# A change to a kernel

A Trainium2 kernel in Tile for eight cores. Each change is traced through the code before it is run; then its result is given, and at the end why.

## The inputs

From the reference program:

~~~python
D_MODEL = 1024
BATCH = 1
SEQ = 256
DEPTH = 2
GRID_W = 64
CTX_LEN = 256
EPS = 1e-6
N_MOD = 9
MIX_W = D_MODEL
POOL_W = MIX_W // 4
GLA_W = MIX_W // 4
ATT_W = MIX_W // 4
FNET_W = MIX_W - POOL_W - GLA_W - ATT_W
POOL_WINDOWS = (2, 4, 8, 16)
POOL_GW = POOL_W // len(POOL_WINDOWS)
GLA_HEADS = 4
GLA_DV = GLA_W // GLA_HEADS
GLA_DK = GLA_DV // 2
GLA_RANK = 16
GLA_TAU = 16.0
GLA_CHUNK = 64
ATT_HD = 64
ATT_QH = ATT_W // ATT_HD
ATT_KVH = 2
ATT_GROUP = ATT_QH // ATT_KVH
ROPE_FREQS = ATT_HD // 4
ROPE_THETA = 10000.0
Q_BLOCK = 128
FNET_HEADS = 4
FNET_HD = FNET_W // FNET_HEADS
D_FF = 2816
PROJ_SIZES = (POOL_W,
              GLA_HEADS * GLA_DK, GLA_HEADS * GLA_DK, GLA_W, GLA_RANK, GLA_RANK, GLA_W,
              ATT_QH * ATT_HD, ATT_KVH * ATT_HD, ATT_KVH * ATT_HD,
              FNET_W)
D_IN = sum(PROJ_SIZES)
kernel_name = 'hybrid_parallel_group_diffusion_block'
_drawn_inputs = setup_float32
def setup_float32(seed: int = 0) -> dict:
    key = jax.random.key(0)
    ks = jax.random.split(key, 24)
    f32 = jnp.float32
    L, D = DEPTH, D_MODEL
    def nrm(k, shape, s):
        return jax.random.normal(k, shape, f32) * s
    return {
        'x': nrm(ks[0], (BATCH, SEQ, D), 1.0),
        'c': nrm(ks[1], (BATCH, D), 1.0),
        'ctx': nrm(ks[2], (BATCH, CTX_LEN, D), 1.0),
        'c_ctx': nrm(ks[3], (D,), 1.0),
        'w_mod': nrm(ks[4], (L, D, N_MOD * D), 0.5 * D ** -0.5),
        'b_mod': nrm(ks[5], (L, N_MOD * D), 0.01),
        'norm_g': 1.0 + nrm(ks[6], (L, 3, D), 0.02),
        'ffn_wg': nrm(ks[7], (L, 2, D, D_FF), D ** -0.5),
        'ffn_wu': nrm(ks[8], (L, 2, D, D_FF), D ** -0.5),
        'ffn_wd': nrm(ks[9], (L, 2, D_FF, D), D_FF ** -0.5),
        'w_in': nrm(ks[10], (L, D, D_IN), D ** -0.5),
        'w_out': nrm(ks[11], (L, MIX_W, D), MIX_W ** -0.5),
        'pool_w': nrm(ks[12], (L, len(POOL_WINDOWS), POOL_GW, POOL_GW), POOL_GW ** -0.5),
        'pool_scale': 1.0 + nrm(ks[13], (L, POOL_W), 0.1),
        'gla_wa': nrm(ks[14], (L, 2, GLA_RANK, GLA_HEADS * GLA_DK), GLA_RANK ** -0.5),
        'gla_ba': nrm(ks[15], (L, 2, GLA_HEADS * GLA_DK), 0.1),
        'gla_norm': 1.0 + nrm(ks[16], (L, GLA_DV), 0.02),
        'att_qnorm': 1.0 + nrm(ks[17], (L, ATT_HD), 0.02),
        'att_knorm': 1.0 + nrm(ks[18], (L, ATT_HD), 0.02),
        'fnet_w': nrm(ks[19], (L, FNET_W, FNET_W), FNET_W ** -0.5),
        'final_norm': 1.0 + nrm(ks[20], (D,), 0.02),
    }
def setup_float32(seed=0):
    import zlib
    import numpy as np
    out = dict(_drawn_inputs(seed))
    spreads = {}
    factors = {'b_mod': 4.073,
     'norm_g': 5.725,
     'pool_scale': 2.929,
     'gla_ba': 8.0,
     'gla_norm': 8.0,
     'att_qnorm': 8.0,
     'att_knorm': 8.0,
     'final_norm': 2.955}
    for name, (base, spread) in spreads.items():
        noise = np.random.default_rng([zlib.crc32(name.encode()), seed]).standard_normal(out[name].shape)
        drawn = base * np.exp(spread * noise) if base else spread * noise
        out[name] = __import__('jax').numpy.asarray(drawn.astype(out[name].dtype))
    for name, factor in factors.items():
        out[name] = (out[name] * factor).astype(out[name].dtype)
    return out
def setup_inputs():
    return {k: jnp.asarray(v).astype(jnp.bfloat16) for k, v in setup_float32(0).items()}
~~~

## The kernel

This version passes the check below. Parts that the changes do not touch are left out, as marked.

~~~python
import heapq
import ml_dtypes
import numpy as np
from concourse import bass, mybir
from concourse.kernels.custom_comms.mesh import tile_mesh_einops_device
BF = mybir.dt.bfloat16
HF = mybir.dt.float16
HS = 64.0
F32 = mybir.dt.float32
I32 = mybir.dt.int32
ACT = mybir.ActivationFunctionType
ALU = mybir.AluOpType
AX = mybir.AxisListType
GROUPS = [list(range(8))]
EPS = 1e-6
EPS_HI = float(np.float32(EPS).astype(ml_dtypes.bfloat16))
# ... lines 17 to 19 left out
STREAMS = ("C", "L")
# ... lines 21 to 28 left out
def _constants():
    n = np.arange(256)
    d = np.arange(64)
    out = {}
    ang = 2 * np.pi * np.outer(n, n) / 256
    out["cn"] = np.cos(ang) / 16
    out["sn"] = -np.sin(ang) / 16
    angd = 2 * np.pi * np.outer(d, d) / 64
    cd, sd = np.cos(angd) / 8, np.sin(angd) / 8
    out["cds"] = np.stack([np.concatenate([cd[:, q * 32:q * 32 + 32], sd[:, q * 32:q * 32 + 32]], 1) for q in range(2)])
    pools = []
    for w in (2, 4, 8, 16):
        lo = np.clip(n - w // 2, 0, 256)
        hi = np.clip(n + w - w // 2, 0, 256)
        p = ((n[None, :] >= lo[:, None]) & (n[None, :] < hi[:, None])) / (hi - lo)[:, None]
        pools.append((p - np.eye(256)).T)
    out["pool"] = np.stack(pools)
# ... lines 46 to 57 stand in the diff
    dec = np.zeros((128, 4, 3, 128))
    dec[:, 0, 0] = same64 & (j <= i)
    dec[:, 2, 0] = same64 & (j > i)
    dec[:, 1, 0] = same64 & (j >= i)
    dec[:, 3, 0] = same64 & (j < i)
    dec[:, 0, 1] = 1.0 * ((j > a2) & (j <= i)) - 1.0 * ((j > i) & (j <= a2))
    dec[:, 2, 1] = -dec[:, 0, 1]
    dec[:, 1, 1] = 1.0 * ((j >= i) & (j < a2)) - 1.0 * ((j >= a2) & (j < i))
    dec[:, 3, 1] = -dec[:, 1, 1]
    dec[:, 0, 2] = hi & (j > a1) & (j <= i)
    dec[:, 2, 2] = ~hi & (j > i) & (j <= a1)
    dec[:, 1, 2] = ~hi & (j >= i) & (j <= a1)
    dec[:, 3, 2] = hi & (j > a1) & (j < i)
    tot = np.zeros((128, 4))
    tot[:, 0:2] = j // 64 == np.arange(2)[None, :]
    tot[:, 2:4] = j // 64 == 1 - np.arange(2)[None, :]
    out["dec"] = np.concatenate([dec.reshape(128, -1), tot], 1) / 16
    sel = np.zeros((2, 128, 2, 128))
    for q in range(2):
        sel[q, :, q, :] = np.eye(128)
    out["sel"] = sel.reshape(256, 256)
    out["ident"] = np.eye(128)
    half = np.zeros((2, 128, 2))
    half[0, :, 0] = half[1, :, 1] = 1.0
    res = {k: np.ascontiguousarray(v.astype(np.float16 if k in ("dec", "sel") else ml_dtypes.bfloat16)) for k, v in out.items()}
    res["half"] = np.ascontiguousarray(half.reshape(256, 2).astype(np.float32))
    return res
def _constants32():
    tok = np.arange(256)
    freqs = 10000.0 ** (-np.arange(16) / 16)
    ang = np.stack([(tok // 64)[:, None] * freqs, (tok % 64)[:, None] * freqs], 1)
    cos, sin = np.cos(ang), np.sin(ang)
    tc_ = np.stack([cos, cos], 2).reshape(256, 64)
    ts_ = np.stack([-sin, sin], 2).reshape(256, 64)
    rope = np.stack([tc_, ts_], 0).reshape(2, 2, 128, 64).transpose(2, 0, 1, 3)
    vec = np.zeros((128, 8))
    vec[:, 0] = np.where(np.arange(128) < 64, 32 ** -0.5, 1.0)
    vec[:, 1] = EPS
    flat = np.concatenate([rope.reshape(128, -1), vec, np.eye(128)], 1)
    return np.ascontiguousarray(flat.astype(np.float32))
def kernel(tc, ins, outs, dbg=None):
    nc = tc.nc
    pid = nc.sync.partition_id()
    head, half = pid // 2, pid % 2
    consts = {k: nc.inline_tensor(v, name="cst_" + k) for k, v in _constants().items()}
    const32 = nc.inline_tensor(_constants32(), name="cst_f32")
    with tc.sbuf_pool(name="cst", bufs=1) as cp, \
# ... lines 105 to 107 left out
        def const(shape, dt, name):
            return cp.tile(shape, dt, name=name)
        def bank(dt=F32, cols=512, parts=128):
            return pp.tile([parts, cols], dt, name="bank", tag="bank", bufs=8)
        def wtile(shape, name, bufs=2, dt=BF):
            return wp.tile(shape, dt, name=name, tag=name, bufs=bufs)
        def act(shape, dt, name, bufs=1):
            return ap.tile(shape, dt, name=name, tag=name, bufs=bufs)
# ... lines 116 to 118 left out
        stage = const([72, 128], BF, "stage")
        nc.scalar.dma_start(out=stage[0:8, :], in_=ins["c"][0].rearrange("(a b) -> a b", b=128))
        nc.scalar.dma_start(out=stage[8:16, :], in_=ins["c_ctx"][:].rearrange("(a b) -> a b", b=128))
        identb = const([128, 128], BF, "identb")
        nc.scalar.dma_start(out=identb[:], in_=consts["ident"][:])
        xrows = const([64, 1024], BF, "xrows")
        nc.scalar.dma_start(out=xrows[0:32, :], in_=ins["ctx"][0])
        nc.scalar.dma_start(out=xrows[32:64, :], in_=ins["x"][0])
        identh = const([128, 128], HF, "identh")
        nc.gpsimd.tensor_copy(identh[:], identb[:])
        wmods = []
        for l, lo, n in ((0, 0, 3), (0, 3072, 6), (1, 0, 3), (1, 3072, 6)):
            wmods.append([l, lo, n, None])
        def wm_tile(k):
            l, lo, n, _ = wmods[k]
            wmods[k][3] = cp.tile([128, 8, n * 128], BF, name=f"wmod{k}", tag=f"wmod{k % 2}", bufs=1)
# ... lines 135 to 140 left out
        bst = const([72, 2, 128], BF, "bst")
# ... lines 142 to 144 left out
        def mm(*args, **kw):
            last_pe[0] = nc.tensor.matmul(*args, **kw)
            return last_pe[0]
# ... lines 148 to 177 left out
        c32 = const([128, 256 + 8 + 128], F32, "c32")
        nc.gpsimd.dma_start(out=c32[:], in_=const32[:])
        rope = c32[:, 0:256].rearrange("p (s t d) -> p s t d", s=2, t=2)
        vec = c32[:, 256:264]
# ... lines 182 to 184 left out
        def load_mix(l):
            wa = wtile([65, 64], "wa")
            nc.vector.memset(wa[0:64, :], 0.0)
            for dd in range(2):
                ld(out=wa[16 * dd:16 * dd + 16, 32 * dd:32 * dd + 32],
                                  in_=ins["gla_wa"][l, dd, :, bass.ds(head * 32, 32)])
                ld(out=wa[64:65, 32 * dd:32 * dd + 32], in_=ins["gla_ba"][l, dd:dd + 1, bass.ds(head * 32, 32)])
            small = wtile([128, 1], "small")
            nc.vector.memset(small[:], 1.0)
            ld(out=small[0:32, 0:1], in_=ins["gla_norm"][l, bass.ds(half * 32, 32)].unsqueeze(1))
            ld(out=small[64:96, 0:1], in_=ins["pool_scale"][l, bass.ds(pid * 32, 32)].unsqueeze(1))
            bd = wtile([128, 96], "bd")
            nc.vector.memset(bd[:], 0.0)
            ld(out=bd[0:64, 0:32], in_=ins["pool_w"][l].rearrange("h c d -> (h c) d")[bass.ds(head * 64, 64), bass.ds(half * 32, 32)])
# ... lines 199 to 206 left out
            wt = wtile([128, 8, 256], "wt")
            m.update(wc=wc, wt=wt)
            def cols(dst, lo, n):
# ... lines 210 to 228 left out
            wo = wtile([128, 1024], "wo")
# ... lines 230 to 246 left out
        def prep_mix(l):
# ... lines 248 to 253 left out
            for qk in range(2):
                nc.gpsimd.tensor_tensor(tcos[:, :, qk, :], rope[:, 0], gf[:, qk:qk + 1, :].broadcast_to([128, 2, 64]), op=ALU.mult)
                for hb in range(2):
                    src = gf[:, qk, :].rearrange("p (a b f) -> p a b f", a=2, b=2)[:, :, 1 - hb, :]
                    for t in range(2):
                        dst = tsin[:, t, qk, :].rearrange("p (a b f) -> p a b f", a=2, b=2)[:, :, hb, :]
                        sn = rope[:, 1, t].rearrange("p (a b f) -> p a b f", a=2, b=2)[:, :, hb, :]
                        nc.gpsimd.tensor_tensor(dst, sn, src, op=ALU.mult)
            small = wtile([128, 1], "smallf", dt=F32)
# ... lines 263 to 284 left out
                nc.vector.tensor_copy(m["wo"][96:128, 512 * n:512 * n + 512], pw[96:128, :])
# ... lines 286 to 322 left out
        def compute_mod(k):
            l, lo, n, w = wmods[k]
            pm = bank()
            for b in range(n):
                for c in range(8):
                    mm(pm[:, 2 * b:2 * b + 2], w[:, c, 128 * b:128 * b + 128], sc[:, :, c],
                                     start=c == 0, stop=c == 7)
            mine = const([128, 2 * n], F32, f"modmine{k}")
            mine_copy[0] = nc.vector.tensor_copy(mine[:], pm[:, 0:2 * n])
            allm = const([128, 8, 2 * n], F32, f"modall{k}")
            tile_mesh_einops_device(tc, allm[:], mine[:], repeat="R p f -> S p R f", replica_groups=GROUPS, stream="M")
            wmods[k][3] = allm
        def finish_mod(k):
            l, lo, n, allm = wmods[k]
            b0 = lo // 128
            nc.vector.tensor_tensor(mod[l][:, b0:b0 + 8 * n, :], allm[:].rearrange("p r (b s) -> p (r b) s", s=2),
                                    bmod(l)[:, b0:b0 + 8 * n].unsqueeze(2).broadcast_to([128, 8 * n, 2]), op=ALU.add)
        def mods(l, j, s):
            if (l, j, s) not in modd:
                si = STREAMS.index(s)
                m = mod[l]
                a = const([128, 8], F32, f"A{l}{j}{s}")
                nc.vector.scalar_tensor_tensor(a[:], m[:, 24 * j + 8:24 * j + 16, si], 1.0,
                                               gains[:, 16 + 24 * l + 8 * j:24 + 24 * l + 8 * j], op0=ALU.add, op1=ALU.mult)
                sh = const([128, 8], F32, f"S{l}{j}{s}")
                nc.vector.tensor_copy(sh[:], m[:, 24 * j:24 * j + 8, si])
                g = const([128, 8], F32, f"G{l}{j}{s}")
                nc.vector.tensor_scalar(g[:], m[:, 24 * j + 16:24 * j + 24, si], 1.0 if j == 1 else 0.5 * HS, None, op0=ALU.mult)
                modd[l, j, s] = (a, sh, g)
            return modd[l, j, s]
        def all_mods(l, js):
            for j in js:
                for s in STREAMS:
                    mods(l, j, s)
        def bc_t(v8):
            return v8.unsqueeze(2).broadcast_to([128, 8, 32])
        def bc_c(v32):
            return v32.unsqueeze(1).broadcast_to([128, 8, 32])
        def norm_stats(s, T, by_act):
            xs = x[s]
            sq = act([128, 8, 32], BF, "sq" + s)
            nc.scalar.activation(sq[:], xs[:], ACT.Square)
            yield T + 0.4
            ps = bank()
            mm(ps[:, 0:32], ones2[:], epsr[:], start=True, stop=False)
            for c in range(8):
                mm(ps[:, 0:32], onesd[:], sq[:, c, :], start=False, stop=c == 7)
            v = ps[:, 0:32]
            y = act([128, 32], F32, "ny" + s)
            if by_act:
# ... lines 373 to 375 left out
                nc.scalar.activation(y[:], y[:], ACT.Exp, scale=-0.5)
                yield T + 1.4
            else:
# ... lines 379 to 382 left out
                nc.vector.tensor_scalar(y[:].bitcast(I32), h[:], -1.0, 1597463007.0, op0=ALU.mult, op1=ALU.add)
                u, q = act([128, 32], F32, "nu" + s), act([128, 32], F32, "nq" + s)
                yield T + 1.2
                nc.vector.tensor_tensor(u[:], y[:], v, op=ALU.mult)
                yield T + 1.45
                nc.vector.tensor_tensor(u[:], u[:], y[:], op=ALU.mult)
                yield T + 1.7
                nc.vector.tensor_scalar(q[:], u[:], 0.375, -1.25, op0=ALU.mult, op1=ALU.add)
                yield T + 1.95
                nc.vector.tensor_tensor(u[:], u[:], q[:], op=ALU.mult)
                yield T + 2.2
                nc.vector.scalar_tensor_tensor(y[:], u[:], 1.875, y[:], op0=ALU.add, op1=ALU.mult)
                yield T + 2.4
            return y
        def bc_t(v8):
            return v8.unsqueeze(2).broadcast_to([128, 8, 32])
        def bc_c(v32):
            return v32.unsqueeze(1).broadcast_to([128, 8, 32])
        full, got, hids = {}, {}, {}
        def gather(s, h):
            full[s] = act([128, 8, 8, 32], HF, "full" + s)
            tile_mesh_einops_device(tc, full[s][:], h[:], repeat="R p c t -> S p c R t", replica_groups=GROUPS, stream=s)
        def norm_gather(s, l, j, T, by_act):
            a, sh, _ = mods(l, j, s)
            xa = act([128, 8, 32], F32, "xa" + s)
            nc.vector.tensor_tensor(xa[:], x[s][:], bc_t(a[:]), op=ALU.mult)
            r = yield from norm_stats(s, T, by_act)
            nc.vector.tensor_tensor(xa[:], xa[:], bc_c(r[:]), op=ALU.mult)
            yield T + (1.8 if by_act else 2.85)
            h = act([128, 8, 32], HF, "h" + s)
            nc.vector.tensor_tensor(h[:], xa[:], bc_t(sh[:]), op=ALU.add)
            dump(f"h{l}{j}{s}", h)
            gather(s, h)
        def scatter(s, gate, mats, T):
            part = act([128, 8, 8, 32], HF, "part" + s)
            n, early = len(mats), 3
            pds = {}
            def products(oc, ks):
                if oc not in pds:
                    pds[oc] = bank()
                for k in ks:
                    lhs, rhs = mats[k]
                    mm(pds[oc][:, 0:256], lhs(oc), rhs, start=k == 0, stop=k == n - 1)
            for oc in range(early):
                products(oc, range(n - 1))
            yield T + 0.131 * (n - 1) * early
            for oc in range(8):
                products(oc, range(n - 1, n) if oc < early else range(n))
                yield T + 0.131 * ((n - 1) * max(early, oc + 1) + oc + 1)
                src = pds[oc][:, 0:256].rearrange("p (s t) -> p s t", s=8)
                if oc % 3:
                    nc.scalar.activation(part[:, oc, :, :], src, ACT.Copy, scale=gate[:, oc:oc + 1])
                else:
                    nc.vector.tensor_scalar(part[:, oc, :, :], src, gate[:, oc:oc + 1], None, op0=ALU.mult)
            got[s] = act([128, 8, 8, 32], HF, "got" + s)
            tile_mesh_einops_device(tc, got[s][:], part[:],
                                    rearrange="R p c S t -> S p R c t", replica_groups=GROUPS, stream=s)
        def reduce_add(s, T):
            ps = bank()
            for r in range(8):
                mm(ps[:, 0:256], identh[:], got[s][:, r, :, :].rearrange("p c t -> p (c t)"), start=r == 0, stop=r == 7)
            yield T + 1.1
            xs = x[s]
            nc.vector.tensor_tensor(xs[:].rearrange("p c t -> p (c t)"), xs[:].rearrange("p c t -> p (c t)"), ps[:, 0:256], op=ALU.add)
            yield T + 1.5
        def ffn(s, l, j, T):
            wg, wu, wd = ffnw[l, j]
            hid, h = act([128, 3, 256], HF, "hid" + s), full[s]
            for f, (lo, m) in enumerate(FT):
                pg = bank()
                for g, w in ((0, wg), (1, wu)):
                    for c in range(8):
                        mm(pg[0:m, 256 * g:256 * g + 256], w[:, c, lo:lo + m], flat(h, c), start=c == 0, stop=c == 7)
                    yield T + 2.3 * f + 1.15 * g + 1.15
                sg = act([128, 256], F32, "sg" + s)
                nc.scalar.activation(sg[0:m, :], pg[0:m, 0:256], ACT.Silu)
                nc.vector.scalar_tensor_tensor(hid[0:m, f, :], sg[0:m, :], 1.0 / HS, pg[0:m, 256:512], op0=ALU.mult, op1=ALU.mult)
            yield T + 7.1
            gate = mods(l, 0 if j == 0 else 2, s)[2]
            yield from scatter(s, gate, [(lambda oc, f=f, m=m: wd[0:m, f, 128 * oc:128 * oc + 128], hid[0:m, f, :])
                                         for f, (lo, m) in enumerate(FT)], T + 7.1)
            R = T + (12.0 if (s, l, j) == ("L", 1, 0) else 13.4)
            yield R
            yield from reduce_add(s, R)
            dump(f"x{l}{'ac'[j]}{s}", x[s])
        def flat(h, c):
# ... lines 469 to 475 stand in the diff
            ld(out=big["dec"][:], in_=consts["dec"][:])
            yield
            ld(out=big["mask"][:], in_=consts["mask"][:])
            ld(out=big["sel"][:], in_=consts["sel"][bass.ds(half * 128, 128), :])
            ld(out=big["half"][:], in_=consts["half"][bass.ds(half * 128, 128), :])
            yield
            ld(out=big["cn"][:], in_=consts["cn"][:].rearrange("(t p) n -> p t n", p=128))
            ld(out=big["sn"][:], in_=consts["sn"][:].rearrange("(t p) n -> p t n", p=128))
            ld(out=big["pool"][:], in_=consts["pool"][:].rearrange("h a b -> (h a) b")[bass.ds(head * 256, 256), :]
                              .rearrange("(t p) n -> p t n", p=128))
            yield
        rTs = {s: const([65, 256], HF, "rT" + s) for s in STREAMS}
        for s in STREAMS:
            nc.vector.memset(rTs[s][64:65, :], 1.0)
# ... lines 490 to 498 stand in the diff
            m = mixw[l]
            wc, wt, h = m["wc"], m["wt"], full[s]
            lat = s == "L"
# ... lines 502 to 543 stand in the diff
                        lt = ls[:, 64 * t + 32 * (g % 2):64 * t + 32 * (g % 2) + 32]
# ... lines 545 to 584 stand in the diff
                t1 = act([128, 256], F32, "t1" + s)
                t2 = act([128, 256], F32, "t2" + s)
                nc.gpsimd.tensor_tensor(t1[:], xf, m["tcos"][:].rearrange("p t k d -> p (t k d)"), op=ALU.mult)
                half_of = lambda a, hb: a.rearrange("p (a b f) -> p a b f", b=2, f=16)[:, :, hb, :]
# ... lines 589 to 625 stand in the diff
                for t in range(2):
# ... lines 627 to 687 stand in the diff
            py = bank()
            for t in range(2):
                mm(py[64:96, 0:256], gg[:, t, 0:32], big["pool"][:, t, :], start=t == 0, stop=t == 1, tile_position=(0, 64))
# ... lines 691 to 764 stand in the diff
        def stream(s):
            lat = s == "L"
            T = 22.0 + (LAG if lat else 0.0)
            yield T
            for l in range(2):
                yield from ffn(s, l, 0, T)
                T += FFN
                yield from norm_gather(s, l, 1, T - 6.65, lat)
                yield T
                if l == 1 and not lat:
                    yield from mix(s, l, False, T)
                    return
                yield from mix(s, l, True, T)
                T += MIX
                yield from norm_gather(s, l, 2, T - 4.8, not lat or l == 1)
                yield T
                yield from ffn(s, l, 1, T)
                T += FFN
                if l == 0:
                    yield from norm_gather(s, 1, 0, T - 6.65, False)
                    yield T
            xa = act([128, 8, 32], F32, "xaL")
            nc.vector.tensor_tensor(xa[:], x[s][:], bc_t(final_g), op=ALU.mult)
            r = yield from norm_stats(s, T, True)
            nc.vector.tensor_tensor(xa[:], xa[:], bc_c(r[:]), op=ALU.mult)
            rows = act([32, 1024], BF, "rows")
            for n in range(2):
                pf = bank(parts=32)
                for c in range(4):
                    nc.tensor.transpose(pf[:, 128 * c:128 * c + 128], xa[:, 4 * n + c, :], ident32)
                if n == 0:
                    nc.vector.tensor_copy(rows[:, 0:512], pf[:])
                else:
                    nc.scalar.copy(rows[:, 512:1024], pf[:])
            allrows = cp.tile([32, 8, 1024], BF, name="allrows", tag="wmod1", bufs=1)
            tile_mesh_einops_device(tc, allrows[:], rows[:], repeat="R p f -> S p R f", replica_groups=GROUPS, stream="L")
            nc.sync.dma_start(out=outs[0][0].rearrange("(r p) f -> p r f", p=32), in_=allrows[:])
        def chain(*gens):
            for g in gens:
                yield from g
        def take(g, n):
            for _ in range(n):
                yield next(g, None)
        def loads():
# ... lines 809 to 816 stand in the diff
                    next(pieces, None)
            for _ in pieces:
                pass
        def side():
            yield 33.0
            compute_mod(1)
            yield 35.0
            prep_mix(0)
            yield 36.6
            finish_mod(1)
# ... lines 827 to 852 stand in the diff
        with tc.manual_schedule(engines={ET.PE, ET.Activation, ET.DVE, ET.SP}):
            compute_mod(0)
            held[0] = mine_copy[0]
            for _ in first_ffn:
                pass
            first_transposes()
            pre = {}
            for s in STREAMS:
                gen = norm_stats(s, 0.0, False)
                while True:
                    try:
                        next(gen)
# ... lines 865 to 868 left out
                nc.vector.tensor_tensor(xn[:], x[s][:], bc_c(r[:]), op=ALU.mult)
                pre[s] = xn
            finish_mod(0)
            for s in STREAMS:
                a, sh, _ = mods(0, 0, s)
                nc.vector.tensor_tensor(pre[s][:], pre[s][:], bc_t(a[:]), op=ALU.mult)
                h = act([128, 8, 32], HF, "h" + s)
                nc.vector.tensor_tensor(h[:], pre[s][:], bc_t(sh[:]), op=ALU.add)
                gather(s, h)
            warm = bank()
            for _ in range(26):
# ... lines 880 to 887 stand in the diff
            while todo:
                t, k, g = heapq.heappop(todo)
                t2 = next(g, None)
                if t2 is not None:
                    heapq.heappush(todo, (t2, k, g))
~~~

## The check

Each version is built for the chip and then run in the instruction-level simulator with its race detector on. The run must end, and the outputs must be finite and agree with the reference within bounds. A version can fail by a data race, a semaphore race, a deadlock, NaN or inf, wrong values, a read of memory that it has not written, or a refusal by the build. The simulator fills memory that was never written with NaN and refuses most reads of bytes that still belong to an earlier tile. Tile gives a tile its slot at its first write; tiles of one tag take their slots in the order in which the code first writes them, while other ready work may be reordered; a deadlock over slots is found when the kernel is built. The race detector takes semaphore waits and drains, with what follows from them, as order. Queue order serves between TensorE's matmuls and transposes, except in the row-tile case below; on another engine it does not order a compute instruction's write after an earlier compute instruction's read, whatever the distance. It also counts as data races, when nothing orders them, two engines on one PSUM bank and 32-partition quadrant, reads included; two matmuls from different row tiles of one tiling mode into one bank and quadrant; and two Pool instructions in which different Q7 cores both read or both write the same 16 partitions, the cores being counted from each operand's start partition. A wait on an engine's compute instruction covers its earlier compute instructions. Most reads of SBUF or PSUM bytes last written under another tensor's name are refused, padding included.

## Change 1, to the kernel above

~~~diff
--- before.py
+++ after.py
@@ -46,12 +46,10 @@
     j = np.arange(128)[:, None]
     i = np.arange(128)[None, :]
     same64, same32 = j // 64 == i // 64, j // 32 == i // 32
-    mask = np.zeros((128, 2, 2, 128))
-    mask[:, 0, 0] = same32 & (i >= j)
-    mask[:, 0, 1] = same64 & (j % 64 < 32) & (i % 64 >= 32)
-    mask[:, 1, 0] = same32 & (i <= j)
-    mask[:, 1, 1] = same64 & (j % 64 >= 32) & (i % 64 < 32)
-    out["mask"] = mask.reshape(128, -1)
+    i32 = np.arange(32)[None, :]
+    mask = np.ones((128, 192))
+    mask[:, :128] = np.concatenate([i32 >= j % 32, i32 <= j % 32] * 2, 1)
+    out["mask"] = mask
     a2 = i // 32 * 32 + 15
     a1 = i // 64 * 64 + 31
     hi = i % 64 >= 32
@@ -469,7 +467,7 @@
             return h[:, c, :, :].rearrange("p r t -> p (r t)")
         kt_keep, vv_keep = {}, {}
         big = {}
-        for k, shp, dt in (("cn", [128, 2, 256], BF), ("sn", [128, 2, 256], BF), ("pool", [128, 2, 256], BF), ("mask", [128, 512], BF),
+        for k, shp, dt in (("cn", [128, 2, 256], BF), ("sn", [128, 2, 256], BF), ("pool", [128, 2, 256], BF), ("mask", [128, 192], BF),
                            ("dec", [128, 12 * 128 + 4], HF), ("sel", [128, 256], HF), ("half", [128, 2], F32)):
             big[k] = const(shp, dt, "big_" + k)
         def load_big():
@@ -490,9 +488,9 @@
         ys = {s: const([128, 256], HF, "y" + s) for s in STREAMS}
         for s in STREAMS:
             nc.vector.memset(ys[s][32:64, :], 0.0)
-        kz = {s: const([128, 2, 2, 64], HF, "kz" + s) for s in STREAMS}
+        vvs = {s: const([128, 2, 192], HF, "vv" + s) for s in STREAMS}
         for s in STREAMS:
-            nc.vector.memset(kz[s][:], 0.0)
+            nc.vector.memset(vvs[s][:, :, 64:128], 1.0)
         state = const([64, 9, 64], F32, "state")
         nc.vector.memset(state[:, 0, :], 0.0)
         def mix(s, l, with_out, T):
@@ -502,42 +500,51 @@
             def cm(dst, lo, n):
                 for c in range(8):
                     mm(dst, wc[:, c, lo:lo + n], flat(h, c), start=c == 0, stop=c == 7)
+            def tm(t):
+                for c in range(8):
+                    mm(p4v[:, t, :], flat(h, c)[:, 128 * t:128 * t + 128], wt[:, c, :], start=c == 0, stop=c == 7)
             p3 = bank()
             cm(p3[0:64, 0:256], 0, 64)
-            yield T + 1.32
+            yield T + 0.9
             rT = rTs[s]
             nc.scalar.copy(rT[0:64, :], p3[0:64, 0:256])
-            p2 = bank()
-            cm(p2[:, 0:256], 64, 128)
-            yield T + 2.52
+            p4 = bank()
+            p4v = p4[:].rearrange("p (t n) -> p t n", t=2)
+            tm(0)
+            yield T + 1.5
             pz = bank()
             for t in range(2):
                 mm(pz[:, 64 * t:64 * t + 64], rT[:, 128 * t:128 * t + 128], m["wa"][:], start=True, stop=True)
-            yield T + 2.64
-            ab = act([128, 128], F32, "ab" + s)
-            nc.scalar.activation(ab[:], pz[:, 0:128], ACT.Abs)
             if with_out:
                 eo = act([64, 256], F32, "eo" + s)[32:64, :]
                 nc.gpsimd.tensor_scalar(eo, rT[32:64, :], 3e4, -43.0, op0=ALU.min, op1=ALU.max)
-            p4 = bank()
-            p4v = p4[:].rearrange("p (t n) -> p t n", t=2)
-            for c in range(8):
-                mm(p4v[:, 0, :], flat(h, c)[:, 0:128], wt[:, c, :], start=c == 0, stop=c == 7)
-            yield T + 3.00
+            yield T + 1.75
+            ab = act([128, 128], F32, "ab" + s)
+            nc.scalar.activation(ab[:], pz[:, 0:128], ACT.Abs)
+            tm(1)
+            yield T + 2.2
             nc.scalar.activation(ab[:], ab[:], ACT.Exp, scale=-1.0)
-            yield T + 3.36
+            yield T + 2.55
             nc.scalar.activation(ab[:], ab[:], ACT.Ln, bias=1.0)
-            qk = act([128, 256], HF, "qk" + s)
-            yield T + 3.84
+            yield T + 2.7
+            p2 = bank()
+            cm(p2[:, 0:256], 64, 128)
+            yield T + 2.9
             ls = act([128, 128], HF, "ls" + s)
             nc.vector.scalar_tensor_tensor(ls[:], pz[:, 0:128], 0.0, ab[:], op0=ALU.min, op1=ALU.subtract)
-            nc.scalar.activation(qk[:], p2[:, 0:256], ACT.Copy, scale=vec[:, 0:1])
-            yield T + 3.90
-            for c in range(8):
-                mm(p4v[:, 1, :], flat(h, c)[:, 128:256], wt[:, c, :], start=c == 0, stop=c == 7)
+            sq = act([128, 2, 128], F32, "asq" + s)
+            nc.scalar.activation(sq[:], p4v[:, :, 0:128], ACT.Square)
+            yield T + 3.2
+            vv = vvs[s]
+            vv_keep[s] = vv
+            nc.scalar.copy(vv[:].rearrange("p t (a d) -> p t a d", a=3)[:, :, 0:3:2, :],
+                           p4v[:, :, 128:256].rearrange("p t (a d) -> p t a d", a=2))
+            ss = act([128, 4], F32, "ass" + s)
+            nc.vector.tensor_reduce(ss[:], sq[:].rearrange("p t (k d) -> p (t k) d", k=2), axis=AX.X, op=ALU.add)
+            yield T + 3.5
             dmat = big["dec"][:, 0:1536].rearrange("p (g l i) -> p g l i", g=4, l=3)
             dtot = big["dec"][:, 1536:1540]
-            pe0, pe1 = bank(), bank()
+            pe0, pe1 = bank(), bank() if with_out else None
             for lv in range(3 if with_out else 1):
                 for g in (2, 3, 0, 1) if with_out else (2, 3):
                     for t in range(2):
@@ -545,40 +552,37 @@
                         rows = slice(32 * g, 32 * g + 32)
                         dst = pe1[rows, 128 * t:128 * t + 128] if lv == 2 else pe0[rows, 256 * lv + 128 * t:256 * lv + 128 * t + 128]
                         mm(dst, lt, dmat[:, g, lv, :], start=True, stop=True, tile_position=(0, 32 * g))
-            for dd in range(2):
-                for t in range(2):
-                    tt = t if dd == 0 else 1 - t
-                    mm(pe1[32 * dd:32 * dd + 32, 256 + 2 * tt:258 + 2 * tt], ls[:, 64 * t + 32 * dd:64 * t + 32 * dd + 32],
-                       dtot[:, 2 * dd:2 * dd + 2], start=True, stop=True, tile_position=(0, 32 * dd))
-            yield T + 5.28
-            sq = act([128, 2, 128], F32, "asq" + s)
-            nc.scalar.activation(sq[:], p4v[:, :, 0:128], ACT.Square)
-            yield T + 5.76
-            ss = act([128, 4], F32, "ass" + s)
-            nc.vector.tensor_reduce(ss[:], sq[:].rearrange("p t (k d) -> p (t k) d", k=2), axis=AX.X, op=ALU.add)
-            vv = act([128, 2, 128], HF, "vv" + s)
-            nc.scalar.copy(vv[:], p4v[:, :, 128:256])
-            yield T + 6.24
+                if lv == 0:
+                    for dd in range(2):
+                        for t in range(2):
+                            tt = t if dd == 0 else 1 - t
+                            mm(pz[32 * dd:32 * dd + 32, 256 + 2 * tt:258 + 2 * tt], ls[:, 64 * t + 32 * dd:64 * t + 32 * dd + 32],
+                               dtot[:, 2 * dd:2 * dd + 2], start=True, stop=True, tile_position=(0, 32 * dd))
+            qk = act([128, 256], HF, "qk" + s)
+            nc.scalar.activation(qk[:], p2[:, 0:256], ACT.Copy, scale=vec[:, 0:1])
+            yield T + 3.7
             nc.scalar.activation(ss[:], ss[:], ACT.Ln, bias=eps_ap, scale=1.0 / 64)
-            yield T + 6.60
+            yield T + 4.0
             nc.scalar.activation(ss[:], ss[:], ACT.Exp, scale=-0.5)
+            yield T + 4.2
             if with_out:
                 p1 = bank()
                 cm(p1[:, 0:256], 192, 128)
-            yield T + 6.96
             e0 = act([128, 256], HF, "e0" + s)
             lo = 0 if with_out else 64
             nc.scalar.activation(e0[lo:128, :], pe0[lo:128, 0:256], ACT.Exp)
             xr = act([128, 2, 2, 64], F32, "axr" + s)
             nc.vector.tensor_tensor(xr[:], p4v[:, :, 0:128].rearrange("p t (k d) -> p t k d", k=2),
                                     ss[:].rearrange("p (t k) -> p t k", t=2).unsqueeze(3).broadcast_to([128, 2, 2, 64]), op=ALU.mult)
-            yield T + 7.32
+            yield T + 4.5
+            dec = act([64, 4], F32, "dec" + s)
+            nc.scalar.activation(dec[:], pz[0:64, 256:260], ACT.Exp)
+            kh = act([64, 256], HF, "kh" + s)
+            nc.vector.tensor_tensor(kh[:], e0[64:128, :], qk[64:128, :], op=ALU.mult)
             if with_out:
                 e2 = act([128, 256], F32, "e2" + s)
                 nc.scalar.activation(e2[:], pe0[:, 256:512], ACT.Exp)
-            kh = act([64, 256], HF, "kh" + s)
-            nc.vector.tensor_tensor(kh[:], e0[64:128, :], qk[64:128, :], op=ALU.mult)
-            yield T + 7.68
+            yield T + 4.7
             qkn = act([128, 2, 2, 64], HF, "qkn" + s)
             xf = xr[:].rearrange("p t k d -> p (t k d)")
             if lat:
@@ -589,37 +593,38 @@
                 sf = m["tsin"][:].rearrange("p t k d -> p (t k d)")
                 for hb in range(2):
                     nc.vector.tensor_tensor(half_of(t2[:], hb), half_of(xf, 1 - hb), half_of(sf, hb), op=ALU.mult)
+            yield T + 5.0
+            pk = bank(HF, 1024)
+            for t in range(2):
+                nc.tensor.transpose(pk[:, 64 * t:64 * t + 64], kh[:, 128 * t:128 * t + 128], identh[0:64, 0:64])
+            if with_out:
+                e1 = act([128, 256], HF, "e1" + s)
+                nc.scalar.activation(e1[:], pe1[:, 0:256], ACT.Exp)
+            yield T + 5.1
+            kz = act([128, 2, 64], HF, "kz" + s)
+            nc.vector.tensor_copy(kz[:].rearrange("p t k -> p (t k)"), pk[:, 0:128])
+            yield T + 5.3
+            if lat:
+                nc.vector.tensor_tensor(qkn[:].rearrange("p t k d -> p (t k d)"), t1[:], t2[:], op=ALU.add)
             else:
                 nc.vector.tensor_tensor(qkn[:].rearrange("p t k d -> p t (k d)"), xr[:].rearrange("p t k d -> p t (k d)"),
                                         m["gf"][:].rearrange("p k d -> p (k d)").unsqueeze(1).broadcast_to([128, 2, 128]), op=ALU.mult)
-            yield T + 9.24
-            pk = bank(HF, 1024)
-            for t in range(2):
-                nc.tensor.transpose(pk[:, 64 * t:64 * t + 64], kh[:, 128 * t:128 * t + 128], identh[0:64, 0:64])
-            dec = act([64, 4], F32, "dec" + s)
-            nc.scalar.activation(dec[:], pe1[0:64, 256:260], ACT.Exp)
             if with_out:
-                e1 = act([128, 256], HF, "e1" + s)
-                nc.scalar.activation(e1[:], pe1[:, 0:256], ACT.Exp)
-            yield T + 8.40
-            pkv = pk[:, 0:128].rearrange("p (t k) -> p t k", t=2)
-            z = kz[s]
-            nc.vector.tensor_copy(z[0:64, :, 0, :], pkv[0:64])
-            nc.scalar.copy(z[64:128, :, 1, :], pkv[64:128])
-            yield T + 8.64
-            if lat:
-                nc.vector.tensor_tensor(qkn[:].rearrange("p t k d -> p (t k d)"), t1[:], t2[:], op=ALU.add)
-            yield T + 8.88
+                q0 = act([64, 256], HF, "q0" + s)
+                nc.gpsimd.tensor_tensor(q0[:], e0[0:64, :], qk[0:64, :], op=ALU.mult)
+            yield T + 5.5
             pkvm = bank()
             kvv = pkvm[0:64, 0:256].rearrange("p (c v) -> p c v", c=4)
             for dd in range(2):
                 for c in range(4):
                     slot = c if dd == 0 else 3 - c
-                    mm(kvv[32 * dd:32 * dd + 32, slot, :], z[:, c // 2, c % 2, 32 * dd:32 * dd + 32],
-                       vv[:, c // 2, 64:128], start=True, stop=True, tile_position=(0, 32 * dd))
+                    rows = slice(64 * (c % 2), 64 * (c % 2) + 64)
+                    mm(kvv[32 * dd:32 * dd + 32, slot, :], kz[rows, c // 2, 32 * dd:32 * dd + 32],
+                       vv[rows, c // 2, 128:192], start=True, stop=True, tile_position=(64 * (c % 2), 32 * dd))
             if with_out:
                 un = act([128, 256], HF, "un" + s)
                 nc.scalar.copy(un[:], p1[:, 0:256])
+            yield T + 5.8
             pq = bank()
             sel = big["sel"][:].rearrange("p (t i) -> p t i", t=2)
             if with_out:
@@ -627,61 +632,48 @@
                     mm(pq[0:64, 256:384], qkn[:, t, 0, :], sel[:, t, :], start=t == 0, stop=t == 1)
             for t in range(2):
                 mm(pq[0:64, 128 * t:128 * t + 128], qkn[:, t, 1, :], identh[:], start=True, stop=True)
-            yield T + 9.48
-            qkT = act([64, 384], HF, "qkT" + s)
-            nq = 384 if with_out else 256
-            nc.scalar.copy(qkT[:, 0:nq], pq[0:64, 0:nq])
-            kt_keep[s], vv_keep[s] = qkT, vv
             base = 0 if s == "C" else 4
             def state_step(c):
                 nc.vector.scalar_tensor_tensor(state[:, base + c + 1, :], state[:, base + c, :], dec[:, c:c + 1], kvv[:, c, :],
                                                op0=ALU.mult, op1=ALU.add)
             state_step(0)
+            yield T + 6.1
+            qkT = act([64, 384], HF, "qkT" + s)
+            nq = 384 if with_out else 256
+            nc.scalar.copy(qkT[:, 0:nq], pq[0:64, 0:nq])
+            kt_keep[s] = qkT
             if not with_out:
                 for c in range(1, 4):
-                    yield T + 9.48 + 0.33 * c
+                    yield T + 6.1 + 0.33 * c
                     state_step(c)
                 return
             qs = [act([64, 256], dt, f"qt{k}" + s) for k, dt in enumerate((BF, HF))]
             ks = [act([64, 256], dt, f"kt{k}" + s) for k, dt in enumerate((BF, HF))]
-            q0 = act([64, 256], HF, "q0" + s)
-            yield T + 9.60
             nc.vector.scalar_tensor_tensor(qs[0][:], e2[0:64, :], 1e16, qk[0:64, :], op0=ALU.min, op1=ALU.mult)
+            state_step(1)
+            yield T + 6.3
             pg = bank()
             for t in range(2):
                 mm(pg[:, 96 * t:96 * t + 96], un[:, 128 * t:128 * t + 128], m["bd"][:], start=True, stop=True)
-            state_step(1)
+            yield T + 6.5
             nc.vector.scalar_tensor_tensor(ks[0][:], e2[64:128, :], 1e16, qk[64:128, :], op0=ALU.min, op1=ALU.mult)
-            yield T + 10.08
+            state_step(2)
+            gg = act([128, 2, 96], HF, "gg" + s)
+            nc.scalar.copy(gg[:].rearrange("p t n -> p (t n)"), pg[:, 0:192])
+            yield T + 6.6
             srcs = ["L", "C"] if lat else ["C"]
             nk = 256 * len(srcs)
             psc = bank()
             for i, so in enumerate(srcs):
                 mm(psc[:, 256 * i:256 * i + 256], qkT[:, 256:384], kt_keep[so][:, 0:256], start=True, stop=True)
-            gg = act([128, 2, 96], HF, "gg" + s)
-            nc.scalar.copy(gg[:].rearrange("p t n -> p (t n)"), pg[:, 0:192])
-            state_step(2)
-            yield T + 10.56
+            nc.scalar.activation(eo, eo, ACT.Exp, scale=-1.0)
+            yield T + 6.8
+            nc.vector.tensor_tensor(qs[1][:], e1[0:64, :], qk[0:64, :], op=ALU.mult)
+            state_step(3)
+            nc.vector.tensor_tensor(ks[1][:], e1[64:128, :], qk[64:128, :], op=ALU.mult)
+            yield T + 7.0
             nm = act([128, 1], F32, "nm" + s)
             nc.vector.tensor_reduce(nm[:], psc[:, 0:nk], axis=AX.X, op=ALU.max, negate=True)
-            state_step(3)
-            yield T + 11.04
-            nc.vector.tensor_tensor(qs[1][:], e1[0:64, :], qk[0:64, :], op=ALU.mult)
-            nc.vector.tensor_tensor(ks[1][:], e1[64:128, :], qk[64:128, :], op=ALU.mult)
-            nc.gpsimd.tensor_tensor(q0[:], e0[0:64, :], qk[0:64, :], op=ALU.mult)
-            pr = act([128, 512], HF, "pr" + s)
-            den = act([128, 1], F32, "den" + s)
-            nc.scalar.activation(pr[:, 0:nk], psc[:, 0:nk], ACT.Exp, bias=nm[:], accum_out=den[:])
-            yield T + 11.28
-            am = []
-            for dd in range(2):
-                pa = bank()
-                for lv in range(2):
-                    for t in range(2):
-                        col = 256 * lv + 128 * t
-                        mm(pa[:, col:col + 128], ks[lv][32 * dd:32 * dd + 32, 128 * t:128 * t + 128],
-                           qs[lv][32 * dd:32 * dd + 32, 128 * t:128 * t + 128], start=True, stop=True)
-                am.append(pa)
             sb = act([64, 4, 64], HF, "sb" + s)
             nc.scalar.copy(sb[0:32, :, :], state[0:32, base:base + 4, :])
             nc.scalar.copy(sb[32:64, :, :], state[32:64, base:base + 4, :][:, ::-1, :])
@@ -691,74 +683,94 @@
             for t in range(2):
                 mm(py[96:128, 0:256], gg[:, t, 32:64], big["cn"][:, t, :], start=t == 0, stop=False, tile_position=(0, 96))
                 mm(py[96:128, 0:256], gg[:, t, 64:96], big["sn"][:, t, :], start=False, stop=t == 1, tile_position=(0, 96))
-            yield T + 11.76
-            amask = big["mask"][:].rearrange("p (d l i) -> p d l i", d=2, l=2)
-            def mask(dd):
-                a = act([128, 2, 2, 128], HF, f"am{dd}" + s)
-                nc.vector.tensor_tensor(a[:], am[dd][:].rearrange("p (l t i) -> p l t i", l=2, t=2),
-                                        amask[:, dd].unsqueeze(2).broadcast_to([128, 2, 2, 128]), op=ALU.mult)
-                am[dd] = a
-            mask(0)
-            nc.scalar.activation(eo, eo, ACT.Exp, scale=-1.0)
+            pa = bank()
+            pam = pa[:, 0:128].rearrange("p (t d i) -> p t d i", t=2, d=2)
+            def blk(t, k):
+                return slice(128 * t + 32 * k, 128 * t + 32 * k + 32)
+            def halves(dd, h2):
+                return (2 * h2, 2 * h2 + 1) if dd == 0 else (2 * h2 + 1, 2 * h2)
+            for t in range(2):
+                for k in range(4):
+                    for dd in range(2):
+                        dk = slice(32 * dd, 32 * dd + 32)
+                        mm(pam[32 * k:32 * k + 32, t, dd, :], ks[0][dk, blk(t, k)], qs[0][dk, blk(t, k)],
+                           start=True, stop=True, tile_position=(32 * dd, 32 * k))
+            for t in range(2):
+                for dd in range(2):
+                    dk = slice(32 * dd, 32 * dd + 32)
+                    for h2 in range(2):
+                        kb, qb = halves(dd, h2)
+                        mm(pa[32 * kb:32 * kb + 32, 128 + 32 * t:160 + 32 * t], ks[1][dk, blk(t, kb)], qs[1][dk, blk(t, qb)],
+                           start=True, stop=True, tile_position=(32 * dd, 32 * kb))
+            yield T + 7.5
+            am = act([128, 192], HF, "am" + s)
+            nc.vector.tensor_tensor(am[:], pa[:, 0:192], big["mask"][:], op=ALU.mult)
+            yield T + 7.7
+            pr = act([128, 512], HF, "pr" + s)
+            nc.scalar.activation(pr[:, 0:nk], psc[:, 0:nk], ACT.Exp, bias=nm[:])
+            yield T + 7.9
+            po = bank()
+            for c in range(4):
+                mm(po[0:64, 64 * c:64 * c + 64], sb[:, c, :], q0[:, 64 * c:64 * c + 64], start=c == 0, stop=False,
+                   skip_group_check=True)
+            amm = am[:, 0:128].rearrange("p (t d i) -> p t d i", t=2, d=2)
+            for t in range(2):
+                for k in range(4):
+                    for dd in range(2):
+                        mm(po[0:64, blk(t, k)], vv[32 * k:32 * k + 32, t, 128:192], amm[32 * k:32 * k + 32, t, dd, :],
+                           start=False, stop=False, skip_group_check=True, tile_position=(32 * k, 0))
+            for t in range(2):
+                for dd in range(2):
+                    for h2 in range(2):
+                        kb, qb = halves(dd, h2)
+                        mm(po[0:64, blk(t, qb)], vv[32 * kb:32 * kb + 32, t, 128:192], am[32 * kb:32 * kb + 32, 128 + 32 * t:160 + 32 * t],
+                           start=False, stop=t == 1 and dd == 1 and h2 == 1, skip_group_check=True, tile_position=(32 * kb, 0))
+            y = ys[s]
+            nc.vector.tensor_scalar(y[64:128, :], py[64:128, 0:256], m["small"][64:128, 0:1], None, op0=ALU.mult)
+            yield T + 8.4
+            ppt = bank(HF, 1024)
+            for k in range(nk // 128):
+                nc.tensor.transpose(ppt[:, 128 * k:128 * k + 128], pr[:, 128 * k:128 * k + 128], identh[:])
             nc.scalar.activation(eo, eo, ACT.Ln, bias=1.0)
-            yield T + 12.24
-            nc.vector.reciprocal(den[:], den[:])
-            dg = act([128, 128], HF, "dg" + s)
-            nc.vector.tensor_scalar(dg[:], identh[:], den[:], None, op0=ALU.mult)
-            yield T + 12.48
-            mask(1)
+            yield T + 8.7
+            prT = act([128, 512], HF, "prT" + s)
+            nc.scalar.copy(prT[:, 0:nk], ppt[:, 0:nk])
+            yield T + 8.9
+            osq = act([64, 256], BF, "osq" + s)
+            nc.scalar.activation(osq[:], po[0:64, 0:256], ACT.Square)
+            yield T + 9.2
             nc.scalar.activation(eo, eo, ACT.Exp, scale=-1.0)
             nc.gpsimd.tensor_tensor(eo, eo, rT[32:64, :], op=ALU.mult)
-            ppt = bank()
-            for k in range(nk // 128):
-                mm(ppt[:, 128 * k:128 * k + 128], pr[:, 128 * k:128 * k + 128], dg[:], start=True, stop=True)
-            yield T + 13.08
-            prT = act([128, 512], HF, "prT" + s)
-            nc.scalar.copy(prT[:, 0:nk], ppt[:, 0:nk])
-            po = bank()
-            for t in range(2):
-                dst = po[0:64, 128 * t:128 * t + 128]
-                for c in (2 * t, 2 * t + 1):
-                    mm(po[0:64, 64 * c:64 * c + 64], sb[:, c, :], q0[:, 64 * c:64 * c + 64], start=c == 2 * t, stop=False,
-                       skip_group_check=True)
-                n = 0
-                for dd in range(2):
-                    for lv in range(2):
-                        n += 1
-                        mm(dst, vv[:, t, 64:128], am[dd][:, lv, t, :], start=False, stop=n == 4, skip_group_check=True)
-            y = ys[s]
-            nc.vector.tensor_scalar(y[64:128, :], py[64:128, 0:256], m["small"][64:128, 0:1], None, op0=ALU.mult)
-            yield T + 13.80
             pat = bank()
             for k in range(nk // 128):
-                mm(pat[0:64, 0:128], vv_keep[srcs[k // 2]][:, k % 2, 0:64],
+                mm(pat[:, 0:128], vv_keep[srcs[k // 2]][:, k % 2, 0:128],
                    prT[:, 128 * k:128 * k + 128], start=k == 0, stop=k == nk // 128 - 1)
-            osq = act([64, 256], BF, "osq" + s)
-            nc.scalar.activation(osq[:], po[0:64, 0:256], ACT.Square)
-            yield T + 14.28
+            yield T + 9.4
             pss = bank()
             mm(pss[0:32, 0:256], ones64[:], osq[:], start=True, stop=True)
-            y2 = act([64, 2, 128], HF, "y2" + s)
-            nc.vector.tensor_tensor(y2[:], pat[0:64, 0:128].unsqueeze(1).broadcast_to([64, 2, 128]),
-                                    big["half"][0:64, :].unsqueeze(2).broadcast_to([64, 2, 128]), op=ALU.mult)
-            yield T + 14.64
+            yield T + 9.7
             rs = act([32, 256], F32, "rs" + s)
             nc.scalar.activation(rs[:], pss[0:32, 0:256], ACT.Ln, bias=eps_ap[0:32])
+            rec = act([128, 128], F32, "rec" + s)[64:128, :]
+            nc.vector.reciprocal(rec, pat[64:128, 0:128])
+            yield T + 10.0
+            y2 = act([64, 2, 128], HF, "y2" + s)
+            for q in range(2):
+                nc.vector.scalar_tensor_tensor(y2[:, q, :], pat[0:64, 0:128], big["half"][0:64, q:q + 1], rec, op0=ALU.mult, op1=ALU.mult)
+            yield T + 10.2
+            nc.scalar.activation(rs[:], rs[:], ACT.Exp, scale=-0.5)
             og = act([32, 256], F32, "og" + s)
             nc.vector.tensor_tensor(og[:], po[0:32, 0:256], eo, op=ALU.mult)
-            yield T + 15.0
-            nc.scalar.activation(rs[:], rs[:], ACT.Exp, scale=-0.5)
-            yield T + 15.4
+            yield T + 10.6
             nc.vector.scalar_tensor_tensor(y[0:32, :], rs[:], m["small"][0:32, 0:1], og[:], op0=ALU.mult, op1=ALU.mult)
             dump(f"y{l}{s}", y)
-            yield T + 16.32
             wo, wo2 = m["wo"], m["wo2"]
             yield from scatter(s, mods(l, 1, s)[2], [(lambda oc: wo2[:, 128 * oc:128 * oc + 128], y2[:].rearrange("p q t -> p (q t)")),
-                                                     (lambda oc: wo[:, 128 * oc:128 * oc + 128], y[:])], T + 16.3)
-            yield T + 22.3
-            yield from reduce_add(s, T + 22.3)
+                                                     (lambda oc: wo[:, 128 * oc:128 * oc + 128], y[:])], T + 10.7)
+            yield T + MIX - 6.2
+            yield from reduce_add(s, T + MIX - 6.2)
             dump(f"x{l}b{s}", x[s])
-        FFN, MIX, LAG = 21.6, 28.5, 10.8
+        FFN, MIX, LAG = 21.6, 22.0, 10.8
         def table(T, name):
             yield T
             nc.scalar.preload_act_table_set(name)
@@ -809,8 +821,8 @@
             mix0 = load_mix(0)
             pieces = chain(load_wmod(1), take(mix0, 7), load_big(), mix0, load_ffn(0, 1), load_wmod(2), load_wmod(3),
                            load_ffn(1, 0), load_mix(1), load_ffn(1, 1))
-            for T, n in ((22.3, 4), (26.6, 5), (34.8, 5), (45.2, 4), (52.5, 10), (66.0, 4), (76.0, 4), (85.0, 5), (95.5, 5),
-                         (106.0, 5), (118.3, 9)):
+            for T, n in ((22.3, 4), (26.6, 5), (34.8, 5), (45.2, 4), (52.3, 4), (58.5, 5), (69.5, 4), (77.5, 6), (88.0, 6),
+                         (98.5, 7), (110.0, 9)):
                 for k in range(n):
                     yield T + 0.9 * k
                     held[0] = last_pe[0]
@@ -827,26 +839,26 @@
             all_mods(0, (1, 2))
             yield 39.5
             prep_cols(0)
-            yield 57.0
+            yield 52.0
             p = prep_out(0)
-            for t in (58.2, 59.4, 61.0):
+            for t in (52.7, 53.4, 65.0):
                 next(p)
                 yield t
-            yield 76.0
+            yield 72.0
             compute_mod(2)
-            yield 78.0
+            yield 74.5
             compute_mod(3)
-            yield 86.0
+            yield 79.9
             finish_mod(2)
             finish_mod(3)
             all_mods(1, (0, 1, 2))
-            yield 100.0
+            yield 93.0
             prep_mix(1)
-            yield 103.0
+            yield 97.0
             prep_cols(1)
-            yield 114.9
+            yield 108.1
             p = prep_out(1)
-            for t in (115.0, 115.1, 115.2):
+            for t in (108.2, 108.3, 108.4):
                 next(p)
                 yield t
         ET = mybir.EngineType
@@ -880,8 +892,8 @@
                 mm(warm[:], identh[:], big_warm[:], start=True, stop=True)
             todo, n = [], 0
             gens = [stream("C"), stream("L"), loads(), side(), table(40.3, "natural_log_exp_and_others"),
-                    table(72.0, "silu_and_others"), table(112.5, "natural_log_exp_and_others"),
-                    table(154.0, "silu_and_others"), table(162.0, "natural_log_exp_and_others")]
+                    table(65.0, "silu_and_others"), table(105.6, "natural_log_exp_and_others"),
+                    table(140.5, "silu_and_others"), table(149.0, "natural_log_exp_and_others")]
             for g in gens:
                 heapq.heappush(todo, (next(g), n, g))
                 n += 1
~~~

### Trace

**Step 1, the diff in order.**
- Mask constant and `big["mask"]`: [128,512] becomes [128,192].
- `kz` const and its zero fill go; `vvs[s]` [128,2,192] HF arrives, columns 64:128 set to 1.0.
- Projections: `tm(t)` into `p4`; `p2` later; `sq`, `ss`, `vv` earlier.
- `pe1` is absent without output; the `dtot` products move to `pz[...,256:260]`.
- `dec` reads `pz`; `kz` becomes an act tile [128,2,64] filled by one copy.
- `kvv` products take K=64 halves with `tile_position=(64*(c%2), 32*dd)`.
- `pa` becomes one bank, `(32*dd, 32*k)` tiles; `am` [128,192].
- `po` products use `(32*k, 0)` and `(32*kb, 0)`.
- Softmax: no `accum_out`, no `dg`; PE transposes into `ppt` (HF); `pat` has 128 rows; `rec` and a new `y2`.
- Times, the table loads and `loads` piece counts change.

**Step 2, the mask.** `i32 >= j % 32` is [128,32] and so is its reverse; two copies give 128 columns in order t, d, i. `pam` views 0:128 as (t=2, d=2, i=32), which agrees. Columns 128:192 are ones; for dd=0 `halves` gives kb 0,2 and qb 1,3, and for dd=1 kb 1,3 and qb 0,2. All four row blocks of 128:192 are therefore written and each pair is fully allowed, as the old masks said.

**Step 3, `vvs`.** The copy's view (a=3), `0:3:2`, fills 0:64 and 128:192; the memset fills 64:128. Reads of `vv[..., 0:128]` and `128:192` find all bytes written under this name. Is the C copy overwritten before L reads it? C of layer 1 is issued far behind L's layer-0 `pat`, and Tile tracks the write after the read.

**Step 4, `pz` reuse.** The `dtot` products write `pz` columns 256:260 while ScalarE and VectorE read 0:128 of the same bank. Their operand `ls` is made by `nc.vector.scalar_tensor_tensor(ls[:], pz[:, 0:128], 0.0, ab[:], ...)`, the last reader, and `ab` comes from the earlier ScalarE read. The data dependency orders them. `start=True` clears bits only, and nothing accumulates there. The row position is 0 throughout, so these matmuls differ in column tile only.

**Step 5, `kvv`.** Formerly `z` held zeros in the unused half and every product used K=128 from row 0. Now:
`mm(kvv[32 * dd:32 * dd + 32, slot, :], kz[rows, c // 2, ...], vv[rows, c // 2, 128:192], start=True, stop=True, tile_position=(64 * (c % 2), 32 * dd))`.
By hand, dd=0: c=0 is rows 0:64, position (0,0), output partitions 0:32, columns 0:64 of `pkvm`. c=1 is rows 64:128, position (64,0), output partitions 0:32, columns 64:128 of the same bank. c=2 returns to (0,0), c=3 to (64,0). dd=1 does the same in quadrant 1, ending with (64,32).
All are 64-row by 32-column tiles: one tiling mode, two row tiles, one bank and quadrant. What orders c=0 before c=1? They share only read inputs, and nothing on another engine stands between them. The Trainium skill's PSUM page says different row tiles may not access one bank at once and that software must synchronise them. Tile gives two TensorE instructions only queue order, which does not serve across row tiles. No printed line adds a wait, so this pair is unordered on every run. Disjoint columns do not help: the collision is by bank and quadrant.

**Step 6, `pa` and `po`.** `pam`, t=0, k=0: dd=0 at (0,0), dd=1 at (32,0), both into `pa[0:32]`. The old code took one `bank()` per dd; now they share. The middle trip (t=0,k=2) has (0,64) then (32,64) in quadrant 2; the last (t=1,k=3) has (0,96) and (32,96). `po`: k=0,1,2,3 give row tiles 0, 32, 64, 96, all adding into `po[0:64]`; (t=0,k=0) and (t=0,k=1) write adjacent columns with no wait. The same conflict twice more. Arithmetically `po` is sound: `start=c == 0` clears the bank's bits in quadrants 0 and 1, later products overwrite or add.

**Step 7, is anything refused before the run?** `y2` uses `nc.vector.scalar_tensor_tensor(y2[:, q, :], pat[0:64, 0:128], big["half"][0:64, q:q + 1], rec, ...)`. One tensor input is PSUM, which is legal. `rec` starts at partition 64 in SBUF and the pointer scalar at 0. The Trainium skill's VectorE page says the compiler back end refuses a `scalar_tensor_tensor` whose SBUF inputs, scalar included, start at different partitions. Whether this check's build runs that back-end test is not shown. It is not a hang case: only one SBUF tensor input exists. This remains a rival: a build refusal would precede the race.

**Step 8, the rest.** The transposes into `ppt` write HF from HF, 4×128 elements, 1 KiB of one bank, even runs. `pat[64:128]` receives the sum of `pr` through the ones columns, so `rec` is the reciprocal denominator. `q0` is written on Pool before `po`. `pe1` is `None` only when `lv` stops at 0. The row tile of `kz`, K=64 at partition 64, matches its operands' start. Slot pressure over eight banks cannot be totalled without the schedule's full order; no cycle is visible.

**Step 9, forecast.** First met in simulation is the `kvv` pair, in C's layer-0 mix, then `pa`, then `po`; each is certain from issue alone. The possible earlier refusal in step 7 depends on an unseen build test, so it ranks second. The expected failure is a PSUM data race between row tiles.

Verdict before the run: it fails with a data race (chance of passing: 8 in 100).

### Result

The version failed with a data race.

~~~text
concourse.bass_interp.WorkerRaceCondition: Worker process crashed during simulation: 1 (exit code 1), 2 (exit code 1), 3 (exit code 1), 4 (exit code 1), 5 (exit code 1), 6 (exit code 1), 7 (exit code 1), 8 (exit code 1)
Worker 1 raised bass_rust.PsumBankConflict: PSUM bank conflict (core 0): PE WRITE(bank_910) and the earlier PE WRITE(bank_910) both use PSUM bank 5, partitions 0-31, and nothing orders them: the earlier instruction is PE instruction #758 and engine PE is only synchronized with PE instructions through #756. PSUM collision: two Tensor Engine matmuls from different row tiles (stationary operands at SBUF partitions 0 and 64, tiling mode 64x32) write the same PSUM bank quadrant (partitions 0-31 and 0-31) without ordering. The PE array runs different row tiles of one tiling mode concurrently; on trn [cut]
Prior Instruction I-911 :  PE Matmult out=[dt.float32@bank_910_set:[[512, 32], [1, 64]]] in=[dt.float16@vvC_165_set+128:[[384, 64], [1, 64]], dt.float16@kzC_904_set:[[128, 64], [1, 32]]] start_tensor_calc=True stop_tensor_calc=True tile_size=(64, 32) tile_position=(0, 0) ldweights=False  layer=timed_kernel
Current Instruction I-912 :  PE Matmult out=[dt.float32@bank_910_set+64:[[512, 32], [1, 64]]] in=[dt.float16@vvC_165_set+24704:[[384, 64], [1, 64]], dt.float16@kzC_904_set+8192:[[128, 64], [1, 32]]] start_tensor_calc=True stop_tensor_calc=True tile_size=(64, 32) tile_position=(64, 0) ldweights=False  layer=timed_kernel
Prior Instruction Traceback:
File "kernel.py", line 902, in kernel
t2 = next(g, None)
File "kernel.py", line 789, in stream
yield from mix(s, l, True, T)
File "kernel.py", line 622, in mix
mm(kvv[32 * dd:32 * dd + 32, slot, :], kz[rows, c // 2, 32 * dd:32 * dd + 32],
~~~

## Trying a fix

Steps 5 and 6 found this fault. I-911 and I-912 are the `kvv` products of `c=0` and `c=1`: stationary partitions 0 and 64, mode 64x32, both into partitions 0-31 of bank 5. The step 6 conflicts in `pa` and `po` need the same cure.

~~~diff
--- before.py
+++ after.py
@@ -47,8 +47,5 @@
     i = np.arange(128)[None, :]
     same64, same32 = j // 64 == i // 64, j // 32 == i // 32
-    i32 = np.arange(32)[None, :]
-    mask = np.ones((128, 192))
-    mask[:, :128] = np.concatenate([i32 >= j % 32, i32 <= j % 32] * 2, 1)
-    out["mask"] = mask
+    out["mask"] = 1.0 * np.concatenate([same32 & (i >= j), same32 & (i <= j), same64 & ~same32], 1)
     a2 = i // 32 * 32 + 15
     a1 = i // 64 * 64 + 31
@@ -468,5 +465,5 @@
         kt_keep, vv_keep = {}, {}
         big = {}
-        for k, shp, dt in (("cn", [128, 2, 256], BF), ("sn", [128, 2, 256], BF), ("pool", [128, 2, 256], BF), ("mask", [128, 192], BF),
+        for k, shp, dt in (("cn", [128, 2, 256], BF), ("sn", [128, 2, 256], BF), ("pool", [128, 2, 256], BF), ("mask", [128, 384], BF),
                            ("dec", [128, 12 * 128 + 4], HF), ("sel", [128, 256], HF), ("half", [128, 2], F32)):
             big[k] = const(shp, dt, "big_" + k)
@@ -615,11 +612,12 @@
             yield T + 5.5
             pkvm = bank()
-            kvv = pkvm[0:64, 0:256].rearrange("p (c v) -> p c v", c=4)
+            kvv = pkvm[:, 0:256].rearrange("p (c v) -> p c v", c=4)
             for dd in range(2):
                 for c in range(4):
                     slot = c if dd == 0 else 3 - c
                     rows = slice(64 * (c % 2), 64 * (c % 2) + 64)
-                    mm(kvv[32 * dd:32 * dd + 32, slot, :], kz[rows, c // 2, 32 * dd:32 * dd + 32],
-                       vv[rows, c // 2, 128:192], start=True, stop=True, tile_position=(64 * (c % 2), 32 * dd))
+                    q0p = 64 * (slot % 2) + 32 * dd
+                    mm(kvv[q0p:q0p + 32, slot, :], kz[rows, c // 2, 32 * dd:32 * dd + 32],
+                       vv[rows, c // 2, 128:192], start=True, stop=True, tile_position=(64 * (c % 2), q0p))
             if with_out:
                 un = act([128, 256], HF, "un" + s)
@@ -635,5 +633,6 @@
             base = 0 if s == "C" else 4
             def state_step(c):
-                nc.vector.scalar_tensor_tensor(state[:, base + c + 1, :], state[:, base + c, :], dec[:, c:c + 1], kvv[:, c, :],
+                nc.vector.scalar_tensor_tensor(state[:, base + c + 1, :], state[:, base + c, :], dec[:, c:c + 1],
+                                               kvv[64 * (c % 2):64 * (c % 2) + 64, c, :],
                                                op0=ALU.mult, op1=ALU.add)
             state_step(0)
@@ -684,6 +683,5 @@
                 mm(py[96:128, 0:256], gg[:, t, 32:64], big["cn"][:, t, :], start=t == 0, stop=False, tile_position=(0, 96))
                 mm(py[96:128, 0:256], gg[:, t, 64:96], big["sn"][:, t, :], start=False, stop=t == 1, tile_position=(0, 96))
-            pa = bank()
-            pam = pa[:, 0:128].rearrange("p (t d i) -> p t d i", t=2, d=2)
+            pa = [bank() for _ in range(3)]
             def blk(t, k):
                 return slice(128 * t + 32 * k, 128 * t + 32 * k + 32)
@@ -694,5 +692,5 @@
                     for dd in range(2):
                         dk = slice(32 * dd, 32 * dd + 32)
-                        mm(pam[32 * k:32 * k + 32, t, dd, :], ks[0][dk, blk(t, k)], qs[0][dk, blk(t, k)],
+                        mm(pa[dd][32 * k:32 * k + 32, 32 * t:32 * t + 32], ks[0][dk, blk(t, k)], qs[0][dk, blk(t, k)],
                            start=True, stop=True, tile_position=(32 * dd, 32 * k))
             for t in range(2):
@@ -701,9 +699,13 @@
                     for h2 in range(2):
                         kb, qb = halves(dd, h2)
-                        mm(pa[32 * kb:32 * kb + 32, 128 + 32 * t:160 + 32 * t], ks[1][dk, blk(t, kb)], qs[1][dk, blk(t, qb)],
+                        mm(pa[2][32 * kb:32 * kb + 32, 32 * t:32 * t + 32], ks[1][dk, blk(t, kb)], qs[1][dk, blk(t, qb)],
                            start=True, stop=True, tile_position=(32 * dd, 32 * kb))
             yield T + 7.5
-            am = act([128, 192], HF, "am" + s)
-            nc.vector.tensor_tensor(am[:], pa[:, 0:192], big["mask"][:], op=ALU.mult)
+            am = act([128, 3, 2, 128], HF, "am" + s)
+            amask = big["mask"][:].rearrange("p (n k i) -> p n k i", n=3, k=4)
+            for n in range(3):
+                nc.vector.tensor_tensor(am[:, n, :, :].rearrange("p t (k i) -> p t k i", k=4),
+                                        pa[n][:, 0:64].rearrange("p (t i) -> p t i", t=2).unsqueeze(2).broadcast_to([128, 2, 4, 32]),
+                                        amask[:, n].unsqueeze(1).broadcast_to([128, 2, 4, 32]), op=ALU.mult)
             yield T + 7.7
             pr = act([128, 512], HF, "pr" + s)
@@ -714,16 +716,8 @@
                 mm(po[0:64, 64 * c:64 * c + 64], sb[:, c, :], q0[:, 64 * c:64 * c + 64], start=c == 0, stop=False,
                    skip_group_check=True)
-            amm = am[:, 0:128].rearrange("p (t d i) -> p t d i", t=2, d=2)
             for t in range(2):
-                for k in range(4):
-                    for dd in range(2):
-                        mm(po[0:64, blk(t, k)], vv[32 * k:32 * k + 32, t, 128:192], amm[32 * k:32 * k + 32, t, dd, :],
-                           start=False, stop=False, skip_group_check=True, tile_position=(32 * k, 0))
-            for t in range(2):
-                for dd in range(2):
-                    for h2 in range(2):
-                        kb, qb = halves(dd, h2)
-                        mm(po[0:64, blk(t, qb)], vv[32 * kb:32 * kb + 32, t, 128:192], am[32 * kb:32 * kb + 32, 128 + 32 * t:160 + 32 * t],
-                           start=False, stop=t == 1 and dd == 1 and h2 == 1, skip_group_check=True, tile_position=(32 * kb, 0))
+                for n in range(3):
+                    mm(po[0:64, 128 * t:128 * t + 128], vv[:, t, 128:192], am[:, n, t, :],
+                       start=False, stop=t == 1 and n == 2, skip_group_check=True)
             y = ys[s]
             nc.vector.tensor_scalar(y[64:128, :], py[64:128, 0:256], m["small"][64:128, 0:1], None, op0=ALU.mult)
~~~

Every quadrant of `pkvm` and of the three `pa` banks now has one row tile, and the `po` products all start at row 0, their unwanted blocks zeroed by the mask. New risks: two more banks, at a point where about five are live in this stream and one in the other; a 384-column mask and a larger `am` in SBUF; PSUM read at partition 64 in `state_step`. An unseen fault behind the first remains possible. Chance of passing: 76 in 100.

The patched version passed the check.

The run confirms that separating the row tiles clears the race, on the simulator and not on a chip. The patch cures the fault: `kvv` and `pa` keep their row tiles, in separate quadrants and banks, with no wait added. It gives up the row tiling of `po` (24 products become 6 at K=128), and takes two more banks and a 384-column mask. No run tested the `pa` or `po` hunks alone.

## Why change 1 failed

The rule, stated in the check and in the Trainium skill's PSUM page, is that different row tiles of one tiling mode may not write one bank and quadrant unordered.

Before the change, zeros in the unused halves of `kz` let each `kvv` product use K=128 from row 0, each `dd` had its own score bank, and `vv` entered `po` at K=128.

A run on a chip would be exposed too: that page reports error 1004 at four or more fp32 columns per matmul, and these write 64 (not run here).

The trace in hindsight. The forecast was right. Step 5 decided it. Steps 2 and 4, rechecked, hold.

Step 9's "each is certain from issue alone" is shown by the run for `kvv` only: the run stopped there, so the `pa` and `po` pairs were not reached. The code supports both, and the patched version removes both.

Step 7's doubt is settled for this build: the failing version reached simulation, and the patched version leaves `y2` and `rec` alone and passes. Step 8 left slot pressure to an untotalled schedule; the patched version, with two banks more, deadlocks nowhere.

To carry over. When zero-padded K=128 matmuls are cut into 64- or 32-row tiles, list for each PSUM bank and 32-partition quadrant the row positions that write it; two different ones of one tiling mode need a real wait or an explicit drain, separate quadrants, separate banks or one common row position, even for disjoint columns.
